# A change to a kernel

A Trainium2 kernel in Tile. Each change is traced through the code before it is run; then its result is given, and at the end why.

## The inputs

From the reference program:

~~~python
D_MODEL = 1024
BATCH = 1
SEQ = 256
DEPTH = 2
GRID_W = 64
CTX_LEN = 256
NA_HEAD_DIM = 64
NA_HEADS = D_MODEL // NA_HEAD_DIM
NA_WIDTH = NA_HEADS * NA_HEAD_DIM
NA_ROWS = 8
NA_COLS = 16
NA_QBLOCK = 128
SSM_HEAD_DIM = 64
SSM_INNER = D_MODEL
SSM_HEADS = SSM_INNER // SSM_HEAD_DIM
SSM_GROUPS = 4
SSM_STATE = 128
SSM_CONV = 5
SSM_CHUNK = 128
SSM_CONV_DIM = SSM_INNER + 2 * SSM_GROUPS * SSM_STATE
EVEN_IN = 3 * NA_WIDTH + SSM_INNER + SSM_CONV_DIM + 2 * SSM_HEADS
EVEN_MIX = NA_WIDTH + SSM_INNER
SC_WIDTH = D_MODEL
SC_CONV = 3
FFN_DIM = 256 * ((8 * D_MODEL // 3 + 255) // 256)
N_EXPERTS = 8
TOP_K = 2
EXPERT_DIM = 7 * D_MODEL // 2
MOE_BLOCK = 128
N_EVEN = (DEPTH + 1) // 2
N_ODD = DEPTH // 2
DEEPNORM_ALPHA = (2 * DEPTH) ** 0.25
DEEPNORM_BETA = (8 * DEPTH) ** -0.25
LN_EPS = 1e-5
RMS_EPS = 1e-5
kernel_name = 'hybrid_natten_ssd_shortconv_moe'
~~~

The reference program's inputs, by name, type and shape:

~~~text
x: float32 [1, 256, 1024]
c: float32 [1, 1024]
ctx: float32 [1, 256, 1024]
c_ctx: float32 [1024]
ada_w: float32 [2, 1024, 6144]
ada_b: float32 [2, 6144]
ln_g: float32 [2, 2, 1024]
ln_b: float32 [2, 2, 1024]
even_w_in: float32 [1, 1024, 6176]
na_rpb: float32 [1, 16, 15, 31]
ssm_conv_w: float32 [1, 5, 2048]
ssm_conv_b: float32 [1, 2048]
ssm_dt_bias: float32 [1, 2, 16]
ssm_a_log: float32 [1, 2, 16]
ssm_d: float32 [1, 16]
ssm_norm_w: float32 [1, 1024]
even_w_out: float32 [1, 2048, 1024]
ffn_w1: float32 [1, 1024, 2816]
ffn_w3: float32 [1, 1024, 2816]
ffn_w2: float32 [1, 2816, 1024]
sc_w_in: float32 [1, 1024, 3072]
sc_conv_w: float32 [1, 3, 1024]
sc_w_out: float32 [1, 1024, 1024]
moe_router: float32 [1, 1024, 8]
moe_w1: float32 [1, 8, 1024, 3584]
moe_w3: float32 [1, 8, 1024, 3584]
moe_w2: float32 [1, 8, 3584, 1024]
~~~

## The kernel

This version passes the check below. Parts that the changes do not touch are left out, as marked.

~~~python
from itertools import islice
import concourse.bass as bass
import concourse.tile as tile
from concourse import mybir
from concourse.masks import make_identity
F32 = mybir.dt.float32
F32R = mybir.dt.float32r
I32 = mybir.dt.int32
U32 = mybir.dt.uint32
AF = mybir.ActivationFunctionType
OP = mybir.AluOpType
AX = mybir.AxisListType
PSUM = bass.MemoryType.PSUM
DRAM = bass.MemoryType.DRAM
P = 128
D = 1024
KT = D // P
T = 256
NTT = T // P
GW = 64
ROWS = T // GW
HD = 64
HEADS = 16
NKR, NKC = 8, 16
GROUPS, HG = 4, 4
CHUNK = 128
FFN = 2816
NF = FFN // P
NE = 8
ED = 3584
NEF = ED // P
CAP = 128
ALPHA = 4 ** 0.25
EPS = 1e-5
NEG = -1e30
SPAN = 5 * 31 + GW
RAW = 2048
NRAW, MORE = 3, 6
NHI, NLO, MOREHI = 4, 4, 2
LATE = 4
EARLY = 4
RATE = 2
REST = 3
ONACT = ((0, 1), (1, 1))
LEFT = 4
X32 = 2
WIDE2 = 1
CHUNKS = ((0, 1024), (1024, 1024), (2048, 1024), (3072, 512))
class Kernel:
    def __init__(self, tc, io, out):
        self.tc, self.nc, self.io, self.out = tc, tc.nc, io, out
        self.pools = {}
    def pool(self, name, bufs=1, **kw):
        if "space" not in kw:
            kw.setdefault("side", "left")
            kw["reuse_waits"] = "tile"
        p = self.pools[name] = self.tc.tile_pool(name=name, bufs=bufs, **kw)
        return p.__enter__()
    def close(self, *names):
        for n in names:
            self.pools.pop(n).__exit__(None, None, None)
    def pad(self, pool, n):
        self.nc.vector.memset(pool.tile([P, n // 4], F32, name=f"pad{n}", bufs=1)[:, 0:1], 0.0)
    def acc(self, name="acc"):
        return self.ps.tile([P, 512], F32, name=name, tag="acc", bufs=4)
    def tmp(self, name="tmp"):
        return self.ps.tile([P, 512], F32, name=name, tag="tmp", bufs=3)
    def split(self, hi, lo, src, eng=None, heng=None):
        nc = self.nc
        if heng is None:
            self.high = nc.scalar.copy(hi, src)
        else:
            heng.tensor_copy(hi, src)
        return (eng or nc.vector).tensor_tensor(lo, src, hi.bitcast(F32), op=OP.subtract)
    def mm3(self, out, ah, al, bh, bl, start, stop):
        mm = self.nc.tensor.matmul
        mm(out, ah, bh, start=start, stop=False)
        mm(out, ah, bl, start=False, stop=False)
        mm(out, al, bh, start=False, stop=stop)
    def background(self, tasks, every):
        self.tasks, self.every, self.loads = tasks, every, 0
    def step(self):
        while self.tasks:
            if next(self.tasks[0], None) is not None:
                return
            self.tasks.pop(0)
    def drain(self):
        self.inside = True
        while self.tasks:
            self.step()
        self.inside = False
    def raw_tile(self):
        pool = next(self.special, None)
        if pool is None:
            pool = self.raws[self.nraw % len(self.raws)]
            self.nraw += 1
        return pool.tile([P, RAW], F32, name="wraw")
    def raw(self, src, kk, cols):
        r = self.raw_tile()
        if not self.inside:
            self.loads += 1
            if self.loads % self.every == 0:
                self.inside = True
                self.step()
                self.inside = False
        v = r[:, :kk * cols].rearrange("p (k c) -> p k c", k=kk)
        self.nc.sync.dma_start(v, src)
        return v
    def behind(self, later, ins):
        self.tc.add_manual_dep(later.ins, ins.ins.name, mybir.DependencyInfo(
            mybir.DependencyClass.NoSync, mybir.DependencyReason.DATA), reason="order")
    def pinned(self, ins):
        return self.tc.keep_in_program_order(ins)
    def granule(self, v):
        n, c = v.shape[1], v.shape[2]
        h = self.his[self.ngran % len(self.his)].tile([P, 1024], F32R, name="whi")
        l = self.wlo.tile([P, 1024], F32R, name="wlo")
        h, l = [t[:, :n * c].rearrange("p (k c) -> p k c", k=n) for t in (h, l)]
        self.ngran += 1
        low = self.split(h, l, v)
        if self.high_fence:
            self.behind(self.high, self.high_fence)
        if self.fences:
            self.behind(low, self.fences.pop(0))
        return h, l
    def by_feature(self, w, c0, cols, first=None):
        ahead = list(first or ())
        for c in range(c0, c0 + cols, 256):
            v = ahead.pop(0) if ahead else self.raw(w[:, :, c:c + 256], KT, 256)
            for f in range(2):
                yield self.granule(v[:, :, f * P:(f + 1) * P])
    def by_k(self, w, kk, cols, last=0):
        g = 1024 // cols
        ks = list(range(0, kk - last, RAW // cols)) + list(range(kk - last, kk + 1))
        for k0, k1 in zip(ks, ks[1:]):
            m = k1 - k0
            v = self.raw(w[:, k0:k0 + m, :], m, cols)
            for k in range(0, m, g):
                h, l = self.granule(v[:, k:k + g, :])
                for i in range(g):
                    yield k0 + k + i, h[:, i, :], l[:, i, :]
    def kpn(self, w):
        return w.rearrange("(k p) n -> p k n", p=P)
    def constants(self):
# ... lines 145 to 148 left out
        self.ident = c.tile([P, P], F32, name="ident")
        make_identity(nc, self.ident)
        self.ones = self.work.tile([P, P], F32, name="ones", bufs=1)
        nc.vector.memset(self.ones, 1.0)
        self.eps = c.tile([P, 1], F32, name="eps")
        nc.vector.memset(self.eps, EPS)
        self.ada_memory(self.work, 512)
        self.ada_bank = lambda: self.ps.tile([P, 512], F32, name="pa", tag="ada", bufs=1)
        crow = self.work.tile([16, P], F32, name="crow", bufs=1)
# ... lines 158 to 161 left out
        self.csil = c.tile([P, KT, 32], F32, name="csil")
        nc.vector.memset(self.csil, 0.0)
        nc.scalar.activation(self.csil[:, :, 0:2], pt[:, 0:16].rearrange("p (r k) -> p k r", r=2), AF.Silu)
        self.modT = [c.tile([P, 2, 48], F32, name=f"modT{i}") for i in range(2)]
    def vector_rows(self):
# ... lines 167 to 176 left out
        for s in self.vec_sets:
            rows = self.tok.tile([P, P], F32, name="vrows", bufs=2)
# ... lines 179 to 183 left out
    def vectors(self):
        nc, c = self.nc, self.const
        self.vecT = {}
        for i, (s, rows) in enumerate(zip(self.vec_sets, self.vec_rows)):
# ... lines 188 to 190 left out
            t = c.tile([P, n], F32, name=f"vecT{i}")
# ... lines 192 to 196 left out
    def ada(self, layer, m0, n, gates=(), cols=True, pin=False):
        nc, io = self.nc, self.io
        c0, c = m0 * D, n * D // 4
# ... lines 200 to 226 left out
        if gates:
            flat = self.dram.tile([4, c], F32, name=f"gates{layer}{m0}")
# ... lines 229 to 232 left out
    def steps(self, task, n):
        self.inside = True
        for _ in range(n):
            next(task)
        self.inside = False
    def ada_memory(self, pool, c):
        self.ada_bias = pool.tile([P, c], F32, name="ada_bias", bufs=1)
        self.nc.gpsimd.memset(self.ada_bias, 0.0)
        self.ada_rows = pool.tile([P, c], F32, name="ada_rows", bufs=1)
    def first_bias(self):
        self.fbias = self.tok.tile([P, 4, P], F32, name="fbias", bufs=1)
        self.nc.gpsimd.memset(self.fbias, 0.0)
        bv = self.io["ada_b"][0:1, 0:2048].rearrange("a (m q j c) -> (a m) j q c", m=2, q=4, j=2)
        for m in range(2):
            for r in range(2):
                self.nc.scalar.dma_start(self.fbias[64 * m + r:64 * m + r + 33:32], bv[m])
    def first_modulation(self, quarter):
# ... lines 250 to 262 left out
        rows = self.tok.tile([P, P], F32, name="frows", bufs=2)
# ... lines 264 to 268 left out
        mv = self.modT[0][:, :, 0:16].rearrange("p r (m k) -> p r m k", m=2)[:, :, :, h]
# ... lines 270 to 272 left out
    def even_inputs(self, quarter):
        nc = self.nc
        for k in range(2 * quarter, 2 * quarter + 2):
# ... lines 276 to 279 left out
            u = self.work.tile([P, 512], F32, name="u32", bufs=2)
# ... lines 281 to 284 left out
            self.first_high.append(self.high)
    def proj_T(self, out, w, uh, ul, n, ks=range(KT)):
        for k in ks:
            self.mm3(out[:, :n], w[0][:, k], w[1][:, k], uh[:, k, :n], ul[:, k, :n], k == 0, k == KT - 1)
        return out[:, :n]
    def proj_tok(self, w, c0, n):
        accs = [self.acc("pK") for _ in range(n // 2)]
        ks = list(self.by_k(w[:, :, c0:c0 + 256], KT, 256))
        for i in range(n):
            for k, wh, wl in ks:
                s = slice(i * P, (i + 1) * P)
                self.mm3(accs[i // 2][:, (i % 2) * 256:(i % 2 + 1) * 256], self.uh[:, k, s], self.ul[:, k, s], wh, wl,
                         k == 0, k == KT - 1)
        return [a.rearrange("p (i c) -> p i c", i=2) for a in accs]
    def conv_silu(self, p, f, ns, dst):
        nc = self.nc
        ci = self.cvp.tile([P, 2, T + 4], F32, name="ci", bufs=2)
# ... lines 302 to 304 left out
        cv = self.cvp.tile([P, 2, T], F32, name="cv", bufs=2)
# ... lines 306 to 312 left out
    def xbc_start(self, quarter):
        for wt, p in self.xbc_first:
            self.proj_T(p, wt, self.uh, self.ul, 2 * T, range(2 * quarter, 2 * quarter + 2))
    def xbc(self):
        nc = self.nc
        for blk in range(4):
            for f in range(4):
# ... lines 320 to 328 left out
                xs = self.cvp.tile([P, 2, T], F32, name="xs", bufs=2)
# ... lines 330 to 342 left out
    def dts(self):
# ... lines 344 to 346 left out
        wd = sp.tile([P, KT, 32], F32, name="wd")
        nc.gpsimd.dma_start(wd, w[:, :, 6144:6176])
        bias = sp.tile([P, 2], F32, name="dtb")
# ... lines 350 to 359 left out
        d4 = sp.tile([P, 512], F32, name="dt4")
        nc.scalar.copy(d4, p4)
        sel = sp.tile([P, 2, 2, 32], F32, name="dtsel")
# ... lines 363 to 374 left out
        self.other = sp.tile([P, P], F32, name="other")
# ... lines 376 to 380 left out
        x = sp.tile([P, CHUNK], F32, name="dx")
        nc.vector.tensor_scalar(x, p[:, :CHUNK], bias[:, 0:1], None, op0=OP.add)
        self.dtx = sp, x, bias
    def decays(self):
        nc = self.nc
        sp, x, bias = self.dtx
        row = lambda name: sp.tile([P, CHUNK], F32, name=name)
        e, z, s = row("de"), row("dz"), row("ds")
        nc.scalar.activation(e, x, AF.Abs)
        nc.scalar.activation(e, e, AF.Exp, scale=-1.0)
# ... lines 391 to 401 left out
        na = sp.tile([P, 1], F32, name="na")
# ... lines 403 to 409 left out
        self.cumd = self.dram.tile([P, CHUNK], F32, name="cumd")
        nc.gpsimd.dma_start(self.cumd, cum)
        last = sp.tile([P, 2], F32, name="last")
# ... lines 413 to 427 left out
        for j, name in enumerate(("dtc", "cumc", "remc", "farc")):
            t = self.ssd.tile([P, 2, 4, HEADS], F32, name=name)
# ... lines 430 to 437 left out
    def scan_group(self, g):
# ... lines 439 to 441 left out
        for d in range(2):
            t = sp.tile([P, 2, 4, CHUNK], F32, name=f"rb{d}", bufs=2)
# ... lines 444 to 451 left out
        cb = sp.tile([P, 2, T], F32, name="cb", bufs=1)
        nc.scalar.copy(cb, pc.rearrange("p (j i) -> p j i", j=2))
        cbm = sp.tile([P, 2, 2, P], F32, name="cbm", bufs=1)
# ... lines 455 to 458 left out
        for q in range(2):
            xw = sp.tile([P, 2, 4, HD], F32, name="xw", bufs=2)
# ... lines 461 to 467 left out
        S = sp.tile([P, 512], F32, name="S", bufs=1)
        nc.scalar.copy(S, pS)
        py = self.tmp("py")
        for h in range(4):
            col = lambda t, d, q: t[:, d, q, 4 * g + h:4 * g + h + 1]
            E = sp.tile([P, 2, 2, CHUNK], F32, name="E", bufs=2)
# ... lines 474 to 478 left out
            O = sp.tile([P, 2, P], F32, name="O", bufs=2)
            for q in range(2):
                nc.scalar.activation(O[:, q, :], rb[q][:, 1 - q, h, :], AF.Exp, bias=col(self.remc, q, q))
            M = sp.tile([P, 2, 2, P], F32, name="M", bufs=2)
            t = sp.tile([P, 2, P], F32, name="Mt", bufs=2)
# ... lines 484 to 496 left out
        for i in range(2):
# ... lines 498 to 504 left out
            for d in range(2):
                t = sp.tile([P, 4, HD], F32, name="yt", bufs=2)
# ... lines 507 to 510 left out
    def gate_norm(self):
        nc, io, sp = self.nc, self.io, self.scr
        w = self.kpn(io["even_w_in"][0])
        zs = sp.tile([P, 2, D], F32, name="zs")
# ... lines 515 to 517 left out
        ss = sp.tile([P, 2, GROUPS], F32, name="ss")
        for i in range(2):
            for g in range(GROUPS):
                yv = self.y[:, i, g * 256:(g + 1) * 256]
                nc.vector.tensor_mul(yv, yv, zs[:, i, g * 256:(g + 1) * 256])
                sq = sp.tile([P, 256], F32, name="sq", bufs=2)
                nc.scalar.activation(sq, yv, AF.Square, accum_out=ss[:, i, g:g + 1])
        nc.scalar.activation(ss, ss, AF.Sqrt, bias=self.eps, scale=1.0 / 256)
# ... lines 526 to 530 left out
    def turn_state(self, k):
        nc = self.nc
        pt = self.tmp()
        for i in range(2):
            nc.tensor.transpose(pt[:, i * P:(i + 1) * P], self.y[:, i, k * P:(k + 1) * P], self.ident)
        u = self.work.tile([P, 512], F32, name="u32", bufs=2)
        nc.vector.tensor_scalar(u[:, :T], pt[:, :T], self.vecT["norm_w"][:, k:k + 1], None, op0=OP.mult)
        self.split(self.sh[:, k, :], self.sl[:, k, :], u[:, :T])
    def values(self, blk):
        w = self.kpn(self.io["even_w_in"][0])
        c = slice(blk * 256, (blk + 1) * 256)
        for i, p in enumerate(self.proj_tok(w, 2048 + blk * 256, 4)):
            self.nc.scalar.copy(self.vtok[:, 2 * i:2 * i + 2, c], p)
    def attend_in(self, pair, wq, wk):
        nc, at = self.nc, self.att
        q = at.tile([P, T], F32, name="q", bufs=2)
        kk = at.tile([P, 2 * T], F32, name="k", bufs=2)
# ... lines 548 to 552 left out
        bias = at.tile([P, 2, 6, GW], F32, name="bias", bufs=1)
# ... lines 554 to 558 left out
    def bias_rows(self, pair):
        rpb = self.io["na_rpb"]
        rows = self.att.tile([P, 2, 224], F32, name="rows", bufs=2)
        for half in range(2):
            src = bass.AP(tensor=rpb.tensor, offset=rpb.offset + 2 * pair * 465 + (5 - half) * 31 - 48,
                          ap=[[1, GW], [465, 2], [1, SPAN]])
            self.nc.gpsimd.dma_start(rows[half * GW:(half + 1) * GW, :, :SPAN], src)
        return rows
    def attend_scores(self, q, kk, bias):
        nc, at = self.nc, self.att
        es = [None] * 4
        for i in range(2):
# ... lines 571 to 577 left out
            for h, s in enumerate(ss):
                nc.vector.tensor_tensor(s[:, :T], s[:, :T],
                                        bias[:, h, 2 - 2 * i:6 - 2 * i, :].rearrange("p r c -> p (r c)"), op=OP.add)
                m = at.tile([P, 4], F32, name="m", bufs=8)
                nc.vector.tensor_reduce(m[:, 0:1], s, axis=AX.X, op=OP.max, negate=True)
                e = at.tile([P, 512], F32, name="e", bufs=5)
# ... lines 584 to 588 left out
    def attend_out(self, pair, es):
        nc, at = self.nc, self.att
        pT = at.tile([P, 2, 4, T], F32, name="pT", bufs=1)
# ... lines 592 to 598 left out
        po = self.acc("po")
# ... lines 600 to 605 left out
    def attention(self):
        w = self.kpn(self.io["even_w_in"][0])
        wq, wk = self.by_feature(w, 0, D), self.by_feature(w, D, D)
        n = HEADS // 2
        self.rows_ahead = self.bias_rows(0)
        a = self.attend_in(0, wq, wk)
        for p in range(n):
            es = self.attend_scores(*a)
            if p + 1 < n:
                a = self.attend_in(p + 1, wq, wk)
            self.turn_state(p)
            self.attend_out(p, es)
# ... lines 618 to 622 left out
        def part(t, i, h, x):
            ah, al, k, wh, wl = x
            s = slice(i * P, (i + 1) * P)
            self.mm3(accs[i][h], ah[:, k, s], al[:, k, s], wh, wl, t == 0, t == total - 1)
# ... lines 627 to 638 left out
    def out_steps(self, todo, h):
        for ah, al, d, wk, k0, n in todo:
            for k, wh, wl in self.by_k(wk[:, :, h * 512:(h + 1) * 512], n, 512):
                yield ah, al, k + k0 + d, wh, wl
    def rstd(self, st):
        nc = self.nc
        mv = self.small.tile([P, 2], F32, name="mv", bufs=2)
        nc.vector.bn_aggr(mv, st)
        rs = self.small.tile([P, 1], F32, name="rs", bufs=2)
        nc.scalar.activation(rs, mv[:, 1:2], AF.Sqrt, bias=self.eps)
        nc.vector.reciprocal(rs, rs)
        return mv, rs
    def ready(self, func, after):
        t = self.small.tile([P, 1], F32, name="ready", bufs=1)
        self.nc.scalar.activation(t, after, func, bias=self.eps, scale=0.0)
    def residual_norm(self, accs, gate, n, factor):
        nc = self.nc
        sts = [self.small.tile([P, 2, 6], F32, name="st", bufs=2) for _ in range(NTT)]
# ... lines 657 to 663 left out
        for i in range(NTT):
            mv, rs = self.rstd(sts[i])
            nm = self.small.tile([P, 1], F32, name="nm", bufs=2)
# ... lines 667 to 673 left out
    def affine(self, pool, layer, s, nlayer, nsc, nsh):
        nc = self.nc
        li = (layer * 2 + s) * KT
        g, b = self.vecT["ln_g"][:, li:li + KT], self.vecT["ln_b"][:, li:li + KT]
        m = self.modT[nlayer][:, 0, :]
        ab = pool.tile([P, 2, KT], F32, name="ab", bufs=2)
        nc.vector.tensor_scalar_add(ab[:, 0], m[:, nsc * KT:(nsc + 1) * KT], 1.0)
        nc.vector.tensor_mul(ab[:, 1], ab[:, 0], b)
        nc.vector.tensor_add(ab[:, 1], ab[:, 1], m[:, nsh * KT:(nsh + 1) * KT])
        nc.vector.tensor_mul(ab[:, 0], ab[:, 0], g)
        return ab
    def turn(self, n, ab, hi, lo, keep=None):
        nc = self.nc
        for k in range(KT):
# ... lines 688 to 690 left out
            u = keep[:, k, :] if keep is not None else self.work.tile([P, 512], F32, name="u32", bufs=2)[:, :T]
# ... lines 692 to 695 left out
            if hi is not None:
                low = self.split(hi[:, k, :], lo[:, k, :], u)
                if k % 4 == 3:
                    self.fences.append(low)
    def norm_rows(self, layer, s, gb):
        for j, v in enumerate(("ln_g", "ln_b")):
            self.nc.sync.dma_start(gb[:, j, :], self.io[v][layer, s:s + 1, :].rearrange("a d -> (a d)")
                                   .partition_broadcast(P))
        return gb
    def keep_residual(self, n, gb, factor):
        stt = self.nc.vector.scalar_tensor_tensor
        for i in range(NTT):
            for h in range(2):
                c = slice(h * 512, (h + 1) * 512)
                r = self.h[:, i, c]
                self.pinned(stt(r, n[:, i, c], factor, gb[:, 0, c], op0=OP.mult, op1=OP.mult))
                yield
                self.pinned(stt(r, gb[:, 1, c], factor, r, op0=OP.mult, op1=OP.add))
                yield
    def ffn(self, uh, ul, hh, hl, first, later):
        nc, io = self.nc, self.io
        ws = [self.by_feature(self.kpn(io[v][0]), 0, FFN, (t,)) for v, t in zip(("ffn_w1", "ffn_w3"), first)]
        for f in range(NF):
            p = self.acc("pf")
            for j in range(2):
                self.proj_T(p[:, j * T:], next(ws[j]), uh, ul, T)
            s = self.fp.tile([P, T], F32, name="fs", bufs=2)
            nc.scalar.activation(s, p[:, :T], AF.Silu)
            nc.vector.tensor_mul(s, s, p[:, T:])
            self.split(hh[:, f, :], hl[:, f, :], s)
            next(later, None)
    def short_conv(self, uh, ul, mh, ml, first, later):
# ... lines 728 to 730 left out
        for ft in range(KT):
# ... lines 732 to 735 left out
            ci = self.fp.tile([P, T + 2], F32, name="sci", bufs=2)
            nc.gpsimd.memset(ci[:, 0:1], 0.0)
            nc.gpsimd.memset(ci[:, T + 1:T + 2], 0.0)
            gc = self.fp.tile([P, T], F32, name="sgc", bufs=2)
            nc.scalar.copy(gc, reg[0])
            nc.vector.tensor_mul(ci[:, 1:T + 1], gc, reg[1])
            cv = self.fp.tile([P, T], F32, name="scv", bufs=2)
# ... lines 743 to 749 left out
    def front(self):
        nc, io = self.nc, self.io
        two = lambda pool, name, k, n=T: (pool.tile([P, k, n], F32R, name=name + "h"),
                                          pool.tile([P, k, n], F32R, name=name + "l"))
        self.uh, self.ul = two(self.pool("u", side="right"), "u", KT, 2 * T)
        cx = self.tok = self.pool("tok")
        self.h = cx.tile([P, 2, D], F32, name="x0")
        self.hctx = cx.tile([P, 2, D], F32, name="hctx")
        xv = io["x"][0].rearrange("(i p) d -> p i d", p=P)
        self.sc1 = self.work.tile([P, 2, KT], F32, name="sc1", bufs=1)
        early = self.pool("early", EARLY)
        self.raws = [self.wraw] * NRAW + [early] * EARLY
# ... lines 762 to 785 left out
        self.raws = [self.wraw] * NRAW
        self.close("early")
        self.close("tok")
        self.vtok = self.pool("v", side="right").tile([P, 4, D], F32, name="vtok")
        self.y = self.pool("y", side="right").tile([P, 2, D], F32, name="y")
        sp = self.ssd = self.pool("ssd")
        self.xtok = sp.tile([P, 4, D], F32, name="xtok")
        self.BT = sp.tile([P, 4, T], F32, name="BT")
        self.CT = sp.tile([P, 4, T], F32, name="CT")
        self.Btok = sp.tile([P, 2, 512], F32, name="Btok")
        self.dskip = sp.tile([P, HEADS], F32, name="dskip")
        nc.gpsimd.dma_start(self.dskip, io["ssm_d"][0:1, :].rearrange("a h -> (a h)").partition_broadcast(P))
        self.tri = sp.tile([P, 2, P], F32, name="tri")
# ... lines 799 to 814 left out
        gates = gp.tile([P, 2, D], F32, name="gates")
# ... lines 816 to 824 left out
        self.raws = [self.wraw] * NRAW + [more]
        self.ah, self.al = two(self.pool("mixa"), "mixa", KT)
        at = self.att = self.pool("att")
        self.window = at.tile([P, GW], F32, name="window")
# ... lines 829 to 837 left out
        self.raws = [self.wraw] * NRAW
        self.close("att", "more0", "y", "v", "u")
        more = self.pool("more1", 4)
        self.raws = [self.wraw] * NRAW + [more] * 4
        self.special = iter([self.wraw] * 10)
        fp = self.fp = self.pool("f", side="right")
        self.h = fp.tile([P, 2, D], F32, name="h")
        nc.sync.dma_start(self.h, xv)
        n = fp.tile([P, 2, D], F32, name="n")
# ... lines 847 to 857 left out
        gb = self.norm_rows(0, 0, fp.tile([P, 2, D], F32, name="rows", bufs=1))
        hh, hl = two(f2, "fh", NF)
        gate1 = fp.tile([P, D], F32, name="gate2")
# ... lines 861 to 863 left out
        self.raws, self.nraw = [more] * 3 + [self.wraw] * NRAW, 0
# ... lines 865 to 874 left out
        gb = self.norm_rows(0, 1, fp.tile([P, 2, D], F32, name="rows", bufs=1))
# ... lines 876 to 880 left out
        self.last = self.pool("last")
        self.n = self.in_last()
        self.wide = self.pool("wide", MORE)
        self.raws, self.nraw = [self.wide] * MORE + [self.wraw] * NRAW, 0
# ... lines 885 to 894 left out
    def route_constants(self):
        nc, lp = self.nc, self.late
        self.pad(lp, 96)
        self.slots = lp.tile([P, P], F32, name="slots")
        nc.gpsimd.iota(self.slots, pattern=[[1, P]], base=0, channel_multiplier=0, allow_small_or_imprecise_dtypes=True)
        t = self.fp.tile([P, P], F32, name="before32")
# ... lines 901 to 903 left out
        self.before = lp.tile([P, P], F32R, name="before")
        nc.gpsimd.tensor_copy(self.before, t)
        self.onesr = lp.tile([P, P], F32R, name="onesr")
        nc.gpsimd.tensor_copy(self.onesr, self.ones)
        self.router = self.work.tile([P, 512], F32, name="u32", bufs=2)[:, :KT * 32].rearrange("p (k e) -> p k e", k=KT)
        nc.gpsimd.memset(self.router, 0.0)
        nc.gpsimd.dma_start(self.router[:, :, :NE], self.kpn(self.io["moe_router"][0]))
        self.groups = lp.tile([P, NE], F32, name="groups")
# ... lines 912 to 915 left out
    def in_last(self):
        return self.last.tile([P, RAW], F32, name="wraw").rearrange("p (i d) -> p i d", i=2)
    def route(self):
# ... lines 919 to 931 left out
        l4 = mo.tile([P, 512], F32, name="x32", bufs=X32)[:, :T]
# ... lines 933 to 939 left out
        lg = mo.tile([P, NTT, NE], F32, name="lg")
        self.pad(mo, 64)
        nc.vector.tensor_copy(lg, pl[:, :NTT * NE].rearrange("p (i e) -> p i e", i=NTT))
        top = mo.tile([P, NTT, 8], F32, name="top")
        idx = mo.tile([P, NTT, 8], U32, name="idx")
# ... lines 945 to 947 left out
        idf = mo.tile([P, NTT, 2], F32, name="idf")
        nc.vector.tensor_copy(idf, idx[:, :, 0:2])
        oh = mo.tile([P, NTT * 2, NE], F32, name="oh")
# ... lines 951 to 953 left out
        A = mo.tile([P, NTT, NE], F32R, name="A")
# ... lines 955 to 959 left out
        last = nc.tensor.matmul(pp[:, 8:16], self.before, A[:, 1, :], start=False, stop=True)
        with self.tc.issue_after(last.ins):
            self.steps(self.gate_task, 1)
        self.pos = mo.tile([P, NTT, NE], F32, name="pos")
        nc.vector.tensor_copy(self.pos, pp[:, 0:16].rearrange("p (i e) -> p i e", i=NTT))
        self.A = A.bitcast(F32)
        gw = mo.tile([P, NTT, 2], F32, name="gw")
# ... lines 967 to 971 left out
        go = mo.tile([P, NTT * 2, NE], F32, name="go")
        nc.vector.tensor_tensor(go, oh, gw.rearrange("p i r -> p (i r)").unsqueeze(2).to_broadcast([P, NTT * 2, NE]),
                                op=OP.mult)
        self.G = mo.tile([P, NTT, NE], F32, name="G")
# ... lines 976 to 978 left out
    def overfull(self):
# ... lines 980 to 983 left out
        cnt = mo.tile([P, NE], F32, name="cnt")
        self.pad(mo, 320)
        nc.vector.tensor_copy(cnt, pp[:, 0:8])
        big = mo.tile([P, 8], F32, name="big")
        bix = mo.tile([P, 8], U32, name="bix")
        nc.vector.max(out=big, in_=cnt)
        nc.vector.max_index(out=bix, in_max=big, in_values=cnt)
        ov = mo.tile([P, 8], F32, name="ov")
        nov = mo.tile([P, 1], F32, name="nov")
        nc.vector.tensor_scalar(ov, big, float(CAP), None, op0=OP.is_gt)
        nc.vector.tensor_reduce(nov, ov, axis=AX.X, op=OP.add)
        self.bixi = mo.tile([P, 8], I32, name="bixi")
        nc.vector.tensor_copy(self.bixi, bix)
        self.bixf = mo.tile([P, 8], F32, name="bixf")
        nc.vector.tensor_copy(self.bixf, bix)
        self.novi = mo.tile([P, 1], I32, name="novi")
        nc.vector.tensor_copy(self.novi, nov)
    def bank(self, name="bank"):
        return self.ps.tile([P, 512], F32, name=name, tag="bank", bufs=8)
    def places(self, pos, A):
        pe = self.mo.tile([P, NTT, 2, CAP], F32R, name="pe", bufs=1)
        for j, (p, a) in enumerate(zip(pos, A)):
            for i in range(NTT):
                one = self.nc.vector.tensor_scalar(pe[:, i, j, :], self.slots, p[i], a[i],
                                                   op0=OP.is_equal, op1=OP.mult)
        return pe, one
    def gathered(self, pe, k0, n, ne=2):
        banks = []
        for k in range(k0, k0 + n):
            if k % 2 == 0:
                banks.append(self.bank())
            c = slice(k * P, (k + 1) * P)
            out = banks[-1][:, k % 2 * 256:k % 2 * 256 + ne * CAP]
            for i in range(NTT):
                for j, part in enumerate((self.nh, self.nl)):
                    self.nc.tensor.matmul(out, part[:, i, c], pe[:, i, :ne].rearrange("p e c -> p (e c)"),
                                          start=(i == 0 and j == 0), stop=(i == NTT - 1 and j == 1))
        return banks
    def modulated(self, banks, k0, j, n, x32, quick=False):
        for k in range(n):
            v = banks[k // 2][:, k % 2 * 256 + j * CAP:k % 2 * 256 + (j + 1) * CAP]
            sc, sh = [self.ab[:, t, k0 + k:k0 + k + 1] for t in range(2)]
            if quick and k % 2:
                self.nc.vector.tensor_scalar(x32[:, k, :], v, sc, sh, op0=OP.mult, op1=OP.add)
            else:
                self.nc.scalar.activation(x32[:, k, :], v, AF.Identity, scale=sc, bias=sh)
    def gather(self, e, xs, quick=False):
        col = lambda t: [[t[:, i, e + j:e + j + 1] for i in range(NTT)] for j in range(2)]
        pe, one = self.places(col(self.pos), col(self.A))
        self.pair = pe, col(self.G)
        x32 = lambda n: (self.mo.tile([P, 512], F32, name="x32", bufs=X32)[:, :n * P]
                         .rearrange("p (k c) -> p k c", k=n))
        if quick:
            self.fences = [one]
            held = []
            for k0 in range(0, KT, 2):
                b = self.gathered(pe, k0, 2)
                held.append(b)
                x = x32(2)
                self.modulated(b, k0, 0, 2, x, True)
                self.fences.append(self.split(*[t[:, k0:k0 + 2, :] for t in xs[0]], x))
            yield
            for k0 in range(0, KT, 4):
# ... lines 1047 to 1049 left out
            yield
        else:
            for k0 in range(0, KT, 4):
                b = self.gathered(pe, k0, 4)
# ... lines 1054 to 1058 left out
    def rest(self, pe, G, j):
# ... lines 1060 to 1066 left out
        back = mo.tile([P, T], F32R, name="back", bufs=2)
        nc.vector.tensor_copy(back, pt[:, :T])
        gs = mo.tile([P, 1], F32, name="gs", bufs=2)
        nc.vector.tensor_copy(gs, pt[:, T:T + 1])
        return back, gs
    def weigh(self, po, gs):
        nc, mo = self.nc, self.hid
        parts = []
        for h in range(2):
            c = slice(h * 512, (h + 1) * 512)
            o = self.mo.tile([P, 512], F32, name="x32", bufs=X32)
            nc.vector.scalar_tensor_tensor(o, po[h], gs, self.gate_last[:, c], op0=OP.mult, op1=OP.mult)
            oh = mo.tile([P, 512], F32R, name="hth", bufs=2)
            ol = mo.tile([P, 512], F32R, name="htl", bufs=2)
            self.split(oh, ol, o)
            parts.append((oh, ol))
        return parts
    def combine(self, parts, back):
        nc = self.nc
        for h, (oh, ol) in enumerate(parts):
            c = slice(h * 512, (h + 1) * 512)
            for i in range(NTT):
                pc = self.bank()
                nc.tensor.matmul(pc, back[:, i * P:(i + 1) * P], oh, start=True, stop=False)
                nc.tensor.matmul(pc, back[:, i * P:(i + 1) * P], ol, start=False, stop=True)
                nc.vector.tensor_add(self.h[:, i, c], self.h[:, i, c], pc)
    def rows3(self, banks, ah, al, wh, wl, start, stop):
        mm = self.nc.tensor.matmul
        at = lambda w, b: w[:, b * 512:(b + 1) * 512]
        for b, p in enumerate(banks):
            mm(p, ah, at(wh, b), start=start, stop=False)
            mm(p, al, at(wh, b), start=False, stop=False)
        for b, p in enumerate(banks):
            mm(p, ah, at(wl, b), start=False, stop=stop)
    def up(self, w, c0, n, x, amid=None):
        banks = [self.bank() for _ in range(n // 512)]
        kk = RAW // n
        for k0 in range(0, KT, kk):
            if amid and k0 == KT // 2:
                amid()
            v = self.raw(w[:, k0:k0 + kk, c0:c0 + n], kk, n)
            for k1 in range(0, kk, 1024 // n):
                wh, wl = self.granule(v[:, k1:k1 + 1024 // n])
                for j in range(1024 // n):
                    k = k0 + k1 + j
                    self.rows3(banks, x[0][:, k], x[1][:, k], wh[:, j], wl[:, j], k == 0, k == KT - 1)
        return banks
    def down(self, w, c0, ht, po):
        n = 4 * len(ht)
        for j, wh, wl in self.by_k(w[:, c0 // P:c0 // P + n], n, D):
            th, tl = ht[j // 4]
            k = c0 // P + j
            self.rows3(po, th[:, j % 4], tl[:, j % 4], wh, wl, k == 0, k == NEF - 1)
    def turn_hidden(self, hs, n, two=True):
        nc = self.nc
        out = []
        for j0 in range(0, n // P, 4):
            pt = self.bank()
            for j in range(4):
                nc.tensor.transpose(pt[:, j * P:(j + 1) * P], hs[:, (j0 + j) * P:(j0 + j + 1) * P], self.ident)
            v = pt.rearrange("p (j c) -> p j c", j=4)
            if two:
                t = [self.hid.tile([P, 512], F32R, name=v, bufs=2).rearrange("p (j c) -> p j c", j=4)
                     for v in ("hth", "htl")]
                self.split(t[0], t[1], v)
            else:
                t = self.mo.tile([P, 512], F32, name="x32", bufs=X32).rearrange("p (j c) -> p j c", j=4)
                nc.scalar.copy(t, v)
            out.append(t)
        return out
    def gate_up(self, hs, banks):
        for b, p in enumerate(banks):
            self.nc.scalar.activation(hs[:, b * 512:(b + 1) * 512], p, AF.Silu)
    def hidden(self, hs, banks):
        for b, p in enumerate(banks):
            s = hs[:, b * 512:(b + 1) * 512]
            self.nc.vector.tensor_mul(s, s, p)
    def experts(self):
        nc, io, mo = self.nc, self.io, self.mo
        w1, w3, w2 = [io[v][0] for v in ("moe_w1", "moe_w3", "moe_w2")]
        def fetch(e):
            xs = []
            for _ in range(2):
                x2 = mo.tile([P, 2, KT * CAP], F32R, name="x2", tag="x2", bufs=3)
                xs.append([x2[:, j].rearrange("p (k c) -> p k c", k=KT) for j in range(2)])
            return xs, self.gather(e, xs, e == 0)
        xs, steps = fetch(0)
        next(steps)
        after = None
        for e in range(NE):
            wu = [self.kpn(w[e]) for w in (w1, w3)]
            wd = self.kpn(w2[e])
            po, last, x = None, None, xs[e % 2]
            for c, (c0, n) in enumerate(CHUNKS):
                def turned():
                    nonlocal last
                    last = c0 - n, self.turn_hidden(hs, n)
                first = self.up(wu[0], c0, n, x, turned if c == 1 else None)
                if e == 0 and c == 0:
                    next(steps)
                    back, gs = self.rest(*self.pair, 0)
                    self.overfull()
                    for _ in self.keep_residual(self.n, self.rows, ALPHA):
                        pass
                hs = self.hid.tile([P, 1024], F32, name="hs", bufs=1)
                self.gate_up(hs, first)
                if c == 0 and after:
                    after, parts = None, after()
                second = self.up(wu[1], c0, n, x)
                self.hidden(hs, second)
                if c > 0:
                    po = po or [self.bank(), self.bank()]
                    self.down(wd, *last, po)
                elif e > 0:
                    self.combine(*parts)
                if c > 0:
                    last = c0, self.turn_hidden(hs, n)
                if e % 2 and e + 1 < NE and c in (1, 2):
                    if c == 1:
                        xn, steps = fetch(e + 1)
                    next(steps)
                if c == 2 and e + 1 < NE:
                    nxt = self.rest(*self.pair, (e + 1) % 2)
            def after(wd=wd, last=last, po=po, gs=gs, back=back):
                self.down(wd, *last, po)
                return self.weigh(po, gs), back
            if e + 1 < NE:
                back, gs = nxt
                if e % 2:
                    xs = xn
        parts = after()
        self.combine(*parts)
        self.last_rows = self.in_last()
        nc.vector.tensor_copy(self.last_rows[:, :, 0:1], po[1][:, 0:2].unsqueeze(2))
        self.norm_rows(1, 1, self.last_rows)
        self.raws = self.ring
        self.spill()
    def spill(self):
        nc, io, mo, tc = self.nc, self.io, self.mo, self.tc
        w1, w3, w2 = [io[v][0] for v in ("moe_w1", "moe_w3", "moe_w2")]
        n = nc.values_load(self.novi[0:1, 0:1], min_val=0, max_val=3,
                           skip_runtime_bounds_check_because="512 choices hold at most three counts above 128")
        turn = mo.tile([P, 1], F32, name="turn")
        nc.vector.memset(turn, 0.0)
        with tc.For_i(0, n) as r:
            e = nc.values_load(self.bixi[0:1, bass.ds(r, 1)], min_val=0, max_val=NE - 1,
                               engines=(mybir.EngineType.SP,),
                               skip_runtime_bounds_check_because="an index among eight")
            m = mo.tile([P, 2, NE], F32, name="sm")
            nc.vector.tensor_scalar(m[:, 0], self.slots[:, 0:NE], turn, None, op0=OP.is_equal)
            nc.vector.tensor_mul(m[:, 0], m[:, 0], self.bixf)
            ef = mo.tile([P, 8], F32, name="sef")
            nc.vector.tensor_reduce(ef[:, 0:1], m[:, 0], axis=AX.X, op=OP.add)
            nc.vector.tensor_scalar(m[:, 1], self.slots[:, 0:NE], ef[:, 0:1], None, op0=OP.is_equal)
            nc.vector.tensor_scalar_add(turn, turn, 1.0)
            for i in range(NTT):
                for j, v in enumerate((self.pos, self.A, self.G)):
                    nc.vector.tensor_mul(m[:, 0], m[:, 1], v[:, i, :])
                    nc.vector.tensor_reduce(ef[:, 2 + 2 * j + i:3 + 2 * j + i], m[:, 0], axis=AX.X, op=OP.add)
            nc.vector.tensor_scalar_add(ef[:, 2:4], ef[:, 2:4], -float(CAP))
            at = lambda j: [ef[:, 2 + 2 * j + i:3 + 2 * j + i] for i in range(NTT)]
            x = mo.tile([P, 2, KT * CAP], F32R, name="x2", tag="x2", bufs=3).bitcast(F32)
            x = [x[:, 0, j * 512:(j + 1) * 512].rearrange("p (k c) -> p k c", k=4) for j in range(2)]
            pe, _ = self.places([at(0)], [at(1)])
            for k0 in range(0, KT, 4):
                self.modulated(self.gathered(pe, k0, 4, 1), k0, 0, 4, x[k0 // 4])
            back, gs = self.rest(pe, [at(2)], 0)
            po = [self.bank(), self.bank()]
            for c0 in range(0, ED, 512):
                hs = self.hid.tile([P, 1024], F32, name="hs", bufs=1)
                for use, w in ((self.gate_up, w1), (self.hidden, w3)):
                    wv = self.kpn(w[bass.ds(e, 1)].rearrange("a k n -> (a k) n"))
                    b = self.bank()
                    for k0 in range(0, KT, 4):
                        v = self.raw(wv[:, k0:k0 + 4, c0:c0 + 512], 4, 512)
                        for k in range(4):
                            nc.tensor.matmul(b, x[k0 // 4][:, k], v[:, k], start=(k0 + k == 0), stop=(k0 + k == KT - 1))
                    use(hs, [b])
                wv = self.kpn(w2[bass.ds(e, 1)].rearrange("a k n -> (a k) n"))
                th, = self.turn_hidden(hs, 512, False)
                for k0 in range(0, 4, 2):
                    k1 = c0 // P + k0
                    v = self.raw(wv[:, k1:k1 + 2, :], 2, D)
                    for k in range(2):
                        for h in range(2):
                            nc.tensor.matmul(po[h], th[:, k0 + k], v[:, k, h * 512:(h + 1) * 512],
                                             start=(k1 + k == 0), stop=(k1 + k == NEF - 1))
            self.combine(self.weigh(po, gs), back)
    def back_end(self):
        nc, io = self.nc, self.io
        mo = self.mo = self.pool("moe")
        self.h = mo.tile([P, 2, D], F32, name="hl")
        self.nh = mo.tile([P, 2, D], F32R, name="nh")
        self.nl = mo.tile([P, 2, D], F32R, name="nl")
# ... lines 1261 to 1263 left out
        self.ps = self.pool("ps2", 8, space=PSUM, reuse_waits="tile")
        self.tmp = self.acc = self.bank
        self.rows = self.norm_rows(1, 0, mo.tile([P, 2, D], F32, name="rows", tag="x2", bufs=3))
        wide2 = self.pool("wide2", WIDE2)
        self.hid = self.pool("hid")
        self.his = self.his + [self.pool("whi2", MOREHI)] * MOREHI
        ring = [self.raws[(self.nraw + j) % len(self.raws)] for j in range(len(self.raws))]
        self.ring = ring[:-1] + [wide2] * WIDE2 + ring[-1:]
        self.raws, self.nraw = self.ring[:-1] + [self.last] + self.ring[-1:], 0
        self.experts()
        self.last_norm(self.last_rows)
    def last_norm(self, gb):
        nc = self.nc
        ov = self.out[0].rearrange("(i p) d -> p i d", p=P)
        sm = lambda name, n: self.small.tile([P, NTT, n], F32, name=name, bufs=1)
        mv, rs, nm = sm("mv2", 2), sm("rs2", 1), sm("nm2", 1)
        for i in range(NTT):
            st = self.small.tile([P, 2, 6], F32, name="st", bufs=2)
            for h in range(2):
                nc.vector.bn_stats(st[:, h, :], self.h[:, i, h * 512:(h + 1) * 512])
            nc.vector.bn_aggr(mv[:, i], st)
        nc.scalar.activation(rs, mv[:, :, 1:2], AF.Sqrt, bias=self.eps)
        nc.vector.reciprocal(rs, rs)
        nc.vector.scalar_tensor_tensor(nm, mv[:, :, 0:1], -1.0, rs, op0=OP.mult, op1=OP.mult)
        for i, h in ((0, 0), (0, 1), (1, 0), (1, 1)):
            s = slice(h * 512, (h + 1) * 512)
            r = self.h[:, i, s]
            if i == h:
                eng = nc.vector if i else nc.gpsimd
                nc.scalar.activation(r, r, AF.Identity, scale=rs[:, i], bias=nm[:, i])
                eng.tensor_tensor(r, r, gb[:, 0, s], op=OP.mult)
                eng.tensor_tensor(r, r, gb[:, 1, s], op=OP.add)
            else:
                nc.vector.scalar_tensor_tensor(r, r, mv[:, i, 0:1], gb[:, 0, s], op0=OP.subtract, op1=OP.mult)
                nc.vector.scalar_tensor_tensor(r, r, rs[:, i], gb[:, 1, s], op0=OP.mult, op1=OP.add)
            nc.sync.dma_start(ov[:, i, s], r)
    def run(self):
        self.const = self.pool("const")
        self.small = self.pool("small", 2)
        self.work = self.pool("work", 2, side="right")
        self.dram = self.pool("dram", 1, space=DRAM)
        self.ps = self.pool("ps", 4, space=PSUM)
        self.wraw = self.pool("wraw", NRAW)
        self.raws, self.nraw, self.special = [self.wraw], 0, iter(())
        self.ngran, self.fences, self.high_fence, self.first_high = 0, [], None, []
        self.tasks, self.every, self.loads, self.inside = [], 1, 0, False
        self.his = [self.pool("whi", NHI)] * NHI
        self.wlo = self.pool("wlo", NLO)
        self.gate_last = self.const.tile([P, D], F32, name="gate_last")
        self.constants()
        self.front()
        self.back_end()
        self.close(*list(self.pools)[::-1])
def tile_backbone(tc, io, out):
    Kernel(tc, io, out).run()
_INS = ['x', 'c', 'ctx', 'c_ctx', 'ada_w', 'ada_b', 'ln_g', 'ln_b', 'even_w_in', 'na_rpb', 'ssm_conv_w', 'ssm_conv_b',
        'ssm_dt_bias', 'ssm_a_log', 'ssm_d', 'ssm_norm_w', 'even_w_out', 'ffn_w1', 'ffn_w3', 'ffn_w2', 'sc_w_in',
        'sc_conv_w', 'sc_w_out', 'moe_router', 'moe_w1', 'moe_w3', 'moe_w2']
_OUTS = [((1, 256, 1024), 'float32')]
def kernel(**inputs):
# ... lines 1324 to 1327 left out
    from concourse.bass_utils import run_bass_kernel_spmd as _run
    nc = _bacc.Bacc("TRN2", target_bir_lowering=False, num_devices=1)
    arrays, args, outs = {}, {}, []
    for name in _INS:
        a = _np.ascontiguousarray(inputs[name])
        arrays[f"in_{name}_dram"] = a
        args[name] = nc.dram_tensor(f"in_{name}_dram", a.shape, _mybir.dt.from_np(a.dtype), kind="ExternalInput").ap()
    for i, (shape, dtype) in enumerate(_OUTS):
        dt = _mybir.dt.from_np(_np.dtype(dtype))
        outs.append(nc.dram_tensor(f"out_{i}_dram", shape, dt, kind="ExternalOutput").ap())
    with _tile.TileContext(nc, schedule_with_timeline_sim=True) as tc:
        tile_backbone(tc, args, outs[0])
    r = _run(nc, [arrays], core_ids=[0])
# ... lines 1341 to 1343 left out
~~~

## The check

Each version is built for the chip and then run in the instruction-level simulator with its race detector on. The run must end, and the outputs must be finite and agree with the reference within bounds. A version can fail by a data race, a semaphore race, a deadlock, NaN or inf, wrong values, a read of memory that it has not written, or a refusal by the build. The simulator fills memory that was never written with NaN and refuses most reads of bytes that still belong to an earlier tile. Tile gives a tile its slot at its first write; tiles of one tag take their slots in the order in which the code first writes them, while other ready work may be reordered; a deadlock over slots is found when the kernel is built.

## Change 1, to the kernel above

~~~diff
--- before.py
+++ after.py
@@ -72,8 +72,10 @@
         else:
             heng.tensor_copy(hi, src)
         return (eng or nc.vector).tensor_tensor(lo, src, hi.bitcast(F32), op=OP.subtract)
-    def mm3(self, out, ah, al, bh, bl, start, stop):
+    def mm3(self, out, ah, al, bh, bl, start, stop, pin=False):
         mm = self.nc.tensor.matmul
+        if pin:
+            mm = lambda *a, **k: self.pinned(self.nc.tensor.matmul(*a, **k))
         mm(out, ah, bh, start=start, stop=False)
         mm(out, ah, bl, start=False, stop=False)
         mm(out, al, bh, start=False, stop=stop)
@@ -1069,21 +1071,21 @@
         gs = mo.tile([P, 1], F32, name="gs", bufs=2)
         nc.vector.tensor_copy(gs, pt[:, T:T + 1])
         return back, gs
-    def weigh(self, po, gs):
+    def weigh(self, po, gs, halves=(0, 1)):
         nc, mo = self.nc, self.hid
         parts = []
-        for h in range(2):
+        for h in halves:
             c = slice(h * 512, (h + 1) * 512)
             o = self.mo.tile([P, 512], F32, name="x32", bufs=X32)
             nc.vector.scalar_tensor_tensor(o, po[h], gs, self.gate_last[:, c], op0=OP.mult, op1=OP.mult)
             oh = mo.tile([P, 512], F32R, name="hth", bufs=2)
             ol = mo.tile([P, 512], F32R, name="htl", bufs=2)
             self.split(oh, ol, o)
-            parts.append((oh, ol))
+            parts.append((h, oh, ol))
         return parts
     def combine(self, parts, back):
         nc = self.nc
-        for h, (oh, ol) in enumerate(parts):
+        for h, oh, ol in parts:
             c = slice(h * 512, (h + 1) * 512)
             for i in range(NTT):
                 pc = self.bank()
@@ -1117,6 +1119,13 @@
             th, tl = ht[j // 4]
             k = c0 // P + j
             self.rows3(po, th[:, j % 4], tl[:, j % 4], wh, wl, k == 0, k == NEF - 1)
+    def down_last(self, w, c0, ht, po):
+        ks = [x for x in self.by_k(w[:, c0 // P:c0 // P + 4], 4, D)]
+        th, tl = ht
+        for h in range(2):
+            for j, wh, wl in ks:
+                s = slice(h * 512, (h + 1) * 512)
+                self.mm3(po[h], th[:, j], tl[:, j], wh[:, s], wl[:, s], False, j == 3, pin=True)
     def turn_hidden(self, hs, n, two=True):
         nc = self.nc
         out = []
@@ -1194,8 +1203,11 @@
                 back, gs = nxt
                 if e % 2:
                     xs = xn
-        parts = after()
-        self.combine(*parts)
+        c0, (ht,) = last
+        self.down_last(wd, c0, ht, po)
+        parts = [self.weigh(po, gs, (h,)) for h in range(2)]
+        for p in parts:
+            self.combine(p, back)
         self.last_rows = self.in_last()
         nc.vector.tensor_copy(self.last_rows[:, :, 0:1], po[1][:, 0:2].unsqueeze(2))
         self.norm_rows(1, 1, self.last_rows)
@@ -1285,18 +1297,17 @@
         nc.scalar.activation(rs, mv[:, :, 1:2], AF.Sqrt, bias=self.eps)
         nc.vector.reciprocal(rs, rs)
         nc.vector.scalar_tensor_tensor(nm, mv[:, :, 0:1], -1.0, rs, op0=OP.mult, op1=OP.mult)
-        for i, h in ((0, 0), (0, 1), (1, 0), (1, 1)):
+        for i, h in ((0, 0), (1, 0), (0, 1), (1, 1)):
             s = slice(h * 512, (h + 1) * 512)
-            r = self.h[:, i, s]
-            if i == h:
-                eng = nc.vector if i else nc.gpsimd
-                nc.scalar.activation(r, r, AF.Identity, scale=rs[:, i], bias=nm[:, i])
-                eng.tensor_tensor(r, r, gb[:, 0, s], op=OP.mult)
-                eng.tensor_tensor(r, r, gb[:, 1, s], op=OP.add)
+            r = v = self.h[:, i, s]
+            if h == 0:
+                nc.vector.scalar_tensor_tensor(v, r, mv[:, i, 0:1], gb[:, 0, s], op0=OP.subtract, op1=OP.mult)
+                nc.vector.scalar_tensor_tensor(v, v, rs[:, i], gb[:, 1, s], op0=OP.mult, op1=OP.add)
             else:
-                nc.vector.scalar_tensor_tensor(r, r, mv[:, i, 0:1], gb[:, 0, s], op0=OP.subtract, op1=OP.mult)
-                nc.vector.scalar_tensor_tensor(r, r, rs[:, i], gb[:, 1, s], op0=OP.mult, op1=OP.add)
-            nc.sync.dma_start(ov[:, i, s], r)
+                nc.scalar.activation(v, r, AF.Identity, scale=rs[:, i], bias=nm[:, i])
+                nc.vector.tensor_tensor(v, v, gb[:, 0, s], op=OP.mult)
+                nc.vector.tensor_tensor(v, v, gb[:, 1, s], op=OP.add)
+            nc.sync.dma_start(ov[:, i, s], v)
     def run(self):
         self.const = self.pool("const")
         self.small = self.pool("small", 2)
~~~

### Trace

**Step 1. The diff by hunk.**
- `mm3` gains `pin=False`; with pin, each matmul goes through `self.pinned`. Touches PE instruction order only.
- `weigh` takes `halves` and appends `(h, oh, ol)`; tags `x32`, `hth`, `htl`, banks `po[h]`.
- `combine` unpacks `h, oh, ol`; tag `bank`, `self.h`.
- `down_last` is new: four granules held in a list, then half 0 over all j, then half 1. Tags `whi`, `wlo`, `wraw`; banks `po[0]`, `po[1]`.
- End of `experts`: `after()` is replaced by `down_last`, two `weigh` calls and two `combine` calls.
- `last_norm`: new order of quarters; h==0 uses two vector `scalar_tensor_tensor`, h==1 uses ScalarE plus two vector ops; GpSimd is dropped.

**Step 2. Callers of the changed tuple.** Is any caller left with the old pair form? `after` returns `self.weigh(po, gs), back`, used by `self.combine(*parts)` for e>0: a list of three-tuples and back. `spill` calls `self.combine(self.weigh(po, gs), back)`. Both use the default halves (0, 1), so h is 0 and 1 as enumerate gave. At the end, `for p in parts: self.combine(p, back)` passes one-element lists. All three match `for h, oh, ol in parts`.

**Step 3. Names after the loop.** At e=7, c=3: c0=3072, n=512, `last = c0, self.turn_hidden(hs, n)`. `turn_hidden` loops j0 over range(0, 4, 4), one trip, so it returns one `[hi, lo]`; `c0, (ht,) = last` unpacks it and `th, tl = ht` works. `wd` is `kpn(w2[7])`. `po` is the two-bank list made at e=7, c=1. `back, gs` were set from `nxt` at the end of e=6; `if e + 1 < NE` is false at e=7, so they remain expert 7's. The closure `after` of e=7 is simply unused; the `after` of e=6 was called at e=7, c=0.

**Step 4. Indices in `down_last`.** `w[:, 24:28]`, kk=4, cols=1024: g=1, `ks` is [0, 2] + [4], so pairs (0,2), (2,4). Each raw is 2x1024 = 2048 columns, which is RAW. Each granule is `v[:, k:k+1, :]`, 1024 wide. Yields j = 0,1,2,3. The old `down` gave k=24..27 with th[:, j]; the same products arise. For each half: th*wh, th*wl, tl*wh, 12 matmuls. The old `rows3` also gave ah*wh, al*wh, ah*wl. Operands are [P,128] and [P,512] F32R, one 2 KiB bank of output, legal.

**Step 5. Accumulation flags.** All starts are False. Is the group open? `down` at c=1 has k == 0 with start=True for both banks, chunk 0 from `turned`; c=2 adds k 8..15; c=3 adds 16..23. `down_last` adds 24..27, stop at j==3 in the third product of each half. Between these, other `start=True` matmuls go to other `bank` tiles, and each tile is its own bank, so the clear over the 2 KiB zero region does not reach `po`, as the Trainium skill states in "PSUM — Partial Sum Buffer". The sum is complete.

**Step 6. Slots held by the list.** Could four live granules exhaust a pool? `wlo` has NLO=4; exactly four are held. Earlier granules are released by earlier `down` matmuls, which need nothing from these. `his` is four entries of `whi` (4 bufs) plus two of `whi2` (2 bufs); four consecutive indices modulo 6 take at most 4 of the first and 2 of the second. No fifth granule is asked for before the matmuls, and `spill` creates none. The raw tiles are freed by the splits alone. Four fits exactly, without a cycle.

**Step 7. Pinning.** The pinned matmuls appear in program order h=0 then h=1; each waits only for granules, `ht` and earlier writes to its bank. All these are earlier in the code. An order constraint that agrees with the code order adds no backward edge. `pinned` already takes a builder's return value in `keep_residual`, and a matmul's return has `.ins` in `route`. The body of `keep_in_program_order` is not printed.

**Step 8. `hth`/`htl`, `x32` and banks in the tail.** The c=2 chunk's two hth tiles A, B are freed by the c=3 `down`. Tile C (c=3) takes one slot, `weigh(h=0)` takes the other, and `weigh(h=1)` needs C's slot. C is read by both halves of `down_last`; `weigh(h=1)` also needs `po[1]` complete, which is after all reads of C. `weigh(h=0)`'s tile is not needed to be free. `x32` alternates two slots, each freed by its split. The combine takes four banks beside two `po` banks, within eight.

**Step 9. Bank collision.** VectorE reads `po[0]` while PE writes `po[1]`: separate tiles, separate banks. The `po[0]` read is a tracked dependency on its last matmul. The `last_rows` copy reads `po[1]` after its last write, its pool slot freed by the raw's splits; `norm_rows` then overwrites it by a tracked DMA.

**Step 10. `last_norm` values.** h==0: (r - mean)*g, then *rs + b, right. h==1: r*rs + nm with nm = -mean*rs, then *g, +b, right. `bn_stats` read all of `self.h` before `rs` exists, and all of an i before any write of that i, through mv. The first h==0 write needs `mv[:, i]`, hence both halves' stats of that i. All four (i, h) pairs are stored once. Scalars are [P,1] F32 in SBUF, inputs are full-partition, so all start in quadrant 0 and the VectorE start-quadrant hang of "VectorE: DVE Perf Modes" cannot arise. Removing GpSimd removes only its own tile-tracked waits.

**Step 11. Left-out lines.** Parts of `experts`' helpers (`gather`, `rest`) and `back_end` are unseen; the changed lines do not depend on their contents beyond shapes used already.

**Step 12. Weighing.** No fault was found. The riskiest access is the four held `wlo` tiles read twice, closed by NLO=4 and by `ks` giving exactly four granules with no later one; the residual risk is how the pin interacts with the scheduler. The forecast is that the version passes.

Verdict before the run: it passes the check (chance of passing: 90 in 100).

### Result

The version passed the check. It also gave the right result on a Trainium2 chip.

## Why change 1 passed

A near version deadlocked:

~~~text
DeadlockException: Deadlock detected!
Tile bank_16417 (needed by I-16378, BassTileLoopBlock from kernel.py::1223) is waiting for a slot of tag 'bank' (without tag= or offset=, a tile's tag is its name) of pool 'ps2' (bufs=8); only 2 of that tag's slots are held (by bank_15736, bank_15737), but this control-flow block can't start until as many are free as its body uses.
If the tiles on a line above must be live at the same time, raise bufs= for their tag or give some of them another tag.
  line 1349, in kernel: with _tile.TileContext(nc, schedule_with_timeline_sim=True) as tc:
~~~

From that version to this one:

~~~diff
--- before.py
+++ after.py
@@ -1072,8 +1072,8 @@
         nc.vector.tensor_copy(gs, pt[:, T:T + 1])
         return back, gs
-    def weigh(self, po, gs):
+    def weigh(self, po, gs, halves=(0, 1)):
         nc, mo = self.nc, self.hid
         parts = []
-        for h in range(2):
+        for h in halves:
             c = slice(h * 512, (h + 1) * 512)
             o = self.mo.tile([P, 512], F32, name="x32", bufs=X32)
@@ -1126,5 +1126,5 @@
             for j, wh, wl in ks:
                 s = slice(h * 512, (h + 1) * 512)
-                self.mm3(po[h], th[:, j], tl[:, j], wh[:, s], wl[:, s], False, j == 3)
+                self.mm3(po[h], th[:, j], tl[:, j], wh[:, s], wl[:, s], False, j == 3, pin=True)
     def turn_hidden(self, hs, n, two=True):
         nc = self.nc
@@ -1206,12 +1206,12 @@
         c0, (ht,) = last
         self.down_last(wd, c0, ht, po)
-        self.raws = self.ring
-        self.spill()
-        parts = self.weigh(po, gs)
-        self.combine(parts, back)
-        self.ready(AF.Sqrt, parts[1][1][:, 0:1].bitcast(F32))
+        parts = [self.weigh(po, gs, (h,)) for h in range(2)]
+        for p in parts:
+            self.combine(p, back)
         self.last_rows = self.in_last()
         nc.vector.tensor_copy(self.last_rows[:, :, 0:1], po[1][:, 0:2].unsqueeze(2))
         self.norm_rows(1, 1, self.last_rows)
+        self.raws = self.ring
+        self.spill()
     def spill(self):
         nc, io, mo, tc = self.nc, self.io, self.mo, self.tc
~~~

The easiest place to break it is the order around `self.spill()`. `po` holds two of the eight `bank` slots of pool `ps2`, and `spill` opens `tc.For_i(0, n)`, whose body allocates `bank` tiles of its own. The message states the deciding rule: a control-flow block cannot start until as many slots of a tag are free as its body uses.

In the near version `self.spill()` stood between `down_last` and `parts = self.weigh(po, gs)`. Both `po` tiles still had readers after the loop: `weigh`, and for `po[1]` also the `last_rows` copy. The message reports only two slots held, by bank_15736 and bank_15737, likely `po[0]` and `po[1]`. Six were free, so the body needs more than six; its exact count is not printed. The reads sat behind the loop and the loop waited for their slots.

In this version both `weigh` calls, both `combine` calls and the `tensor_copy` from `po[1]` precede `self.spill()`. The four `pc` banks of the combines also end at their adds, so no bank is needed across the loop.

The granules fit too: `down_last` holds four, `NLO` is 4, and six high slots exist. Every `po` matmul in `down_last` continues the group opened at k = 0. The pin, the `halves` argument and the dropped `self.ready` call do not touch the reported slot count; none of them was run alone.

The trace in hindsight. Steps 5, 6 and 8 carry most of the forecast, and their counts hold on recount: k 24 to 27 added to 0 to 23, four granules against four `wlo` slots, four combine banks beside two of `po`. The trace missed the nearest danger. Step 6 mentions `spill` only for granules, and step 8 stops at "within eight", without asking what the loop block needs free or whether `po` is read after it. Step 7 rested on the unprinted body of `keep_in_program_order`; the result settles that doubt for this use. Step 11's left-out lines caused no failure.

To carry over. When a change moves the last reads of PSUM tiles near a `For_i` whose body uses the same tag, check that every read comes before the loop, or that enough slots of the tag stay free beside the tiles still to be read: by the message, the block starts only when as many slots are free as its body uses.
